# Sliding-window layer: rescheduled bias evacuation of the key/value and query projections and rescheduled key copy on ScalarE and VectorE

A Trainium2 kernel in raw Bass, reviewed for correctness before it was run.

## The reference

~~~python
import math
import jax
import jax.numpy as jnp
from jax import lax
import numpy as np
D_MODEL = 2048
BATCH = 1
SEQ = 256
DEPTH = 2
ROPE_THETA = 10000.0
RMS_EPS = 1e-6
DIFF_SUBLN_EPS = 1e-5
A_HEAD_DIM = 128
A_HEADS = D_MODEL // 256
A_WIDTH = A_HEADS * A_HEAD_DIM
MOBA_BLOCK = 256
MOBA_TOPK = 3
MOBA_Q_CHUNK = 64
B_HEAD_DIM = 128
B_HEADS = D_MODEL // 512
B_WIDTH = 2 * B_HEADS * B_HEAD_DIM
DENSE_Q_BLOCK = 128
EVEN_IN = 3 * A_WIDTH + 3 * B_WIDTH
EVEN_OUT = A_WIDTH + B_WIDTH
C_HEAD_DIM = 64
C_Q_HEADS = D_MODEL // C_HEAD_DIM
C_KV_HEADS = C_Q_HEADS // 8
C_WINDOW = 128
C_Q_WIDTH = C_Q_HEADS * C_HEAD_DIM
C_KV_WIDTH = C_KV_HEADS * C_HEAD_DIM
ODD_IN = C_Q_WIDTH + 2 * C_KV_WIDTH
FFN_HIDDEN = -(-8 * D_MODEL // (3 * 256)) * 256
N_EVEN = (DEPTH + 1) // 2
N_ODD = DEPTH // 2
N_MOD = 6
kernel_name = "hybrid_moba_diff_swa_adaln_trunk"
def rms_norm(x, w=None, eps=RMS_EPS):
    xf = x.astype(jnp.float32)
    y = xf * lax.rsqrt(jnp.mean(xf * xf, axis=-1, keepdims=True) + eps)
    if w is not None:
        y = y * w.astype(jnp.float32)
    return y.astype(x.dtype)
def rope_tables(seq, dim):
    pos = jnp.arange(seq, dtype=jnp.float32)
    inv_freq = ROPE_THETA ** (-jnp.arange(0, dim, 2, dtype=jnp.float32) / dim)
    ang = pos[:, None] * inv_freq[None, :]
    return jnp.cos(ang), jnp.sin(ang)
def apply_rope(x, cos, sin):
    xf = x.astype(jnp.float32)
    half = xf.shape[-1] // 2
    x1, x2 = xf[..., :half], xf[..., half:]
    out = jnp.concatenate([x1 * cos - x2 * sin, x2 * cos + x1 * sin], axis=-1)
    return out.astype(x.dtype)
def split_heads(t, n_heads, head_dim):
    bsz, seq, _ = t.shape
    return t.reshape(bsz, seq, n_heads, head_dim).transpose(0, 2, 1, 3)
def merge_heads(t):
    bsz, nh, seq, dh = t.shape
    return t.transpose(0, 2, 1, 3).reshape(bsz, seq, nh * dh)
def lambda_init_fn(layer):
    return 0.8 - 0.6 * math.exp(-0.3 * layer)
def moba_attention(q, k, v):
    bsz, nh, seq, dh = q.shape
    nb = -(-seq // MOBA_BLOCK)
    padded = nb * MOBA_BLOCK
    if padded != seq:
        pad = ((0, 0), (0, 0), (0, padded - seq), (0, 0))
        q, k, v = jnp.pad(q, pad), jnp.pad(k, pad), jnp.pad(v, pad)
    topk = min(MOBA_TOPK, nb)
    n_chunks = padded // MOBA_Q_CHUNK
    scale = dh ** -0.5
    kb = k.reshape(bsz, nh, nb, MOBA_BLOCK, dh)
    vb = v.reshape(bsz, nh, nb, MOBA_BLOCK, dh)
    k_mean = jnp.mean(kb.astype(jnp.float32), axis=3)
    q_chunks = jnp.moveaxis(q.reshape(bsz, nh, n_chunks, MOBA_Q_CHUNK, dh), 2, 0)
    b_idx = jnp.arange(bsz)[:, None, None, None]
    h_idx = jnp.arange(nh)[None, :, None, None]
    blk_ids = jnp.arange(nb)
    q_offs = jnp.arange(MOBA_Q_CHUNK)
    k_offs = jnp.arange(MOBA_BLOCK)
    def one_chunk(args):
        qi, ci = args
        q_pos = ci * MOBA_Q_CHUNK + q_offs
        own = (ci * MOBA_Q_CHUNK) // MOBA_BLOCK
        gate = jnp.einsum('bhqd,bhnd->bhqn', qi.astype(jnp.float32), k_mean)
        gate = jnp.where(blk_ids < own, gate, -jnp.inf)
        _, sel = lax.top_k(gate, topk)
        sel_valid = sel < own
        k_sel = kb[b_idx, h_idx, sel]
        v_sel = vb[b_idx, h_idx, sel]
        s_sel = jnp.einsum('bhqd,bhqjkd->bhqjk', qi, k_sel).astype(jnp.float32) * scale
        s_sel = jnp.where(sel_valid[..., None], s_sel, -jnp.inf)
        k_own = lax.dynamic_index_in_dim(kb, own, axis=2, keepdims=False)
        v_own = lax.dynamic_index_in_dim(vb, own, axis=2, keepdims=False)
        s_own = jnp.einsum('bhqd,bhkd->bhqk', qi, k_own).astype(jnp.float32) * scale
        k_pos = own * MOBA_BLOCK + k_offs
        s_own = jnp.where(k_pos[None, :] <= q_pos[:, None], s_own, -jnp.inf)
        logits = jnp.concatenate(
            [s_sel.reshape(bsz, nh, MOBA_Q_CHUNK, topk * MOBA_BLOCK), s_own], axis=-1)
        p = jax.nn.softmax(logits, axis=-1).astype(v.dtype)
        p_sel = p[..., :topk * MOBA_BLOCK].reshape(bsz, nh, MOBA_Q_CHUNK, topk, MOBA_BLOCK)
        p_own = p[..., topk * MOBA_BLOCK:]
        return (jnp.einsum('bhqjk,bhqjkd->bhqd', p_sel, v_sel)
                + jnp.einsum('bhqk,bhkd->bhqd', p_own, v_own))
    out = lax.map(one_chunk, (q_chunks, jnp.arange(n_chunks)))
    out = jnp.moveaxis(out, 0, 2).reshape(bsz, nh, padded, dh)
    return out[:, :, :seq]
def diff_attention(q, k, v, lam):
    bsz, n2, seq, dh = q.shape
    nh = n2 // 2
    n_blocks = seq // DENSE_Q_BLOCK
    scale = dh ** -0.5
    k_pos = jnp.arange(seq)
    q_offs = jnp.arange(DENSE_Q_BLOCK)
    q_blocks = jnp.moveaxis(q.reshape(bsz, n2, n_blocks, DENSE_Q_BLOCK, dh), 2, 0)
    def one_block(args):
        qi, bi = args
        q_pos = bi * DENSE_Q_BLOCK + q_offs
        s = jnp.einsum('bhqd,bhkd->bhqk', qi, k).astype(jnp.float32) * scale
        s = jnp.where(k_pos[None, :] <= q_pos[:, None], s, -jnp.inf)
        p = jax.nn.softmax(s, axis=-1).reshape(bsz, nh, 2, DENSE_Q_BLOCK, seq)
        w = (p[:, :, 0] - lam * p[:, :, 1]).astype(v.dtype)
        return jnp.einsum('bhqk,bhkd->bhqd', w, v)
    out = lax.map(one_block, (q_blocks, jnp.arange(n_blocks)))
    return jnp.moveaxis(out, 0, 2).reshape(bsz, nh, seq, v.shape[-1])
def sliding_window_sink_attention(q, k, v, sinks):
    bsz, n_q, seq, dh = q.shape
    n_kv = k.shape[1]
    grp = n_q // n_kv
    n_blocks = seq // C_WINDOW
    scale = dh ** -0.5
    pad = ((0, 0), (0, 0), (C_WINDOW, 0), (0, 0))
    kp, vp = jnp.pad(k, pad), jnp.pad(v, pad)
    q_blocks = jnp.moveaxis(q.reshape(bsz, n_kv, grp, n_blocks, C_WINDOW, dh), 3, 0)
    sink_logits = sinks.astype(jnp.float32).reshape(1, n_kv, grp, 1, 1)
    q_offs = jnp.arange(C_WINDOW)
    k_offs = jnp.arange(2 * C_WINDOW)
    def one_block(args):
        qi, bi = args
        kw = lax.dynamic_slice_in_dim(kp, bi * C_WINDOW, 2 * C_WINDOW, axis=2)
        vw = lax.dynamic_slice_in_dim(vp, bi * C_WINDOW, 2 * C_WINDOW, axis=2)
        q_pos = bi * C_WINDOW + q_offs
        k_pos = (bi - 1) * C_WINDOW + k_offs
        rel = q_pos[:, None] - k_pos[None, :]
        mask = (rel >= 0) & (rel < C_WINDOW) & (k_pos[None, :] >= 0)
        s = jnp.einsum('bkgqd,bksd->bkgqs', qi, kw).astype(jnp.float32) * scale
        s = jnp.where(mask, s, -jnp.inf)
        sink = jnp.broadcast_to(sink_logits, s.shape[:-1] + (1,))
        p = jax.nn.softmax(jnp.concatenate([s, sink], axis=-1), axis=-1)[..., :-1]
        return jnp.einsum('bkgqs,bksd->bkgqd', p.astype(v.dtype), vw)
    out = lax.map(one_block, (q_blocks, jnp.arange(n_blocks)))
    return jnp.moveaxis(out, 0, 3).reshape(bsz, n_q, seq, dh)
def even_mixer(h, w_in, w_out, lam_vecs, subln_w, lambda_init, cos_r, sin_r):
    proj = h @ w_in
    splits = [A_WIDTH, 2 * A_WIDTH, 3 * A_WIDTH,
              3 * A_WIDTH + B_WIDTH, 3 * A_WIDTH + 2 * B_WIDTH]
    aq, ak, av, bq, bk, bv = jnp.split(proj, splits, axis=-1)
    aq = apply_rope(split_heads(aq, A_HEADS, A_HEAD_DIM), cos_r, sin_r)
    ak = apply_rope(split_heads(ak, A_HEADS, A_HEAD_DIM), cos_r, sin_r)
    av = split_heads(av, A_HEADS, A_HEAD_DIM)
    ya = moba_attention(aq, ak, av)
    bq = apply_rope(split_heads(bq, 2 * B_HEADS, B_HEAD_DIM), cos_r, sin_r)
    bk = apply_rope(split_heads(bk, 2 * B_HEADS, B_HEAD_DIM), cos_r, sin_r)
    bv = split_heads(bv, B_HEADS, 2 * B_HEAD_DIM)
    lv = lam_vecs.astype(jnp.float32)
    lam = (jnp.exp(jnp.sum(lv[0] * lv[1])) - jnp.exp(jnp.sum(lv[2] * lv[3]))
           + lambda_init)
    yb = diff_attention(bq, bk, bv, lam)
    yb = rms_norm(yb, subln_w, DIFF_SUBLN_EPS) * (1.0 - lambda_init)
    y = jnp.concatenate([merge_heads(ya), merge_heads(yb)], axis=-1)
    return y @ w_out
def odd_mixer(h, w_in, b_in, w_out, b_out, sinks, cos_r, sin_r):
    proj = h @ w_in + b_in
    q, k, v = jnp.split(proj, [C_Q_WIDTH, C_Q_WIDTH + C_KV_WIDTH], axis=-1)
    q = apply_rope(split_heads(q, C_Q_HEADS, C_HEAD_DIM), cos_r, sin_r)
    k = apply_rope(split_heads(k, C_KV_HEADS, C_HEAD_DIM), cos_r, sin_r)
    v = split_heads(v, C_KV_HEADS, C_HEAD_DIM)
    y = sliding_window_sink_attention(q, k, v, sinks)
    return merge_heads(y) @ w_out + b_out
def swiglu(h, w_in, w_out):
    gate, up = jnp.split(h @ w_in, 2, axis=-1)
    return (jax.nn.silu(gate) * up) @ w_out
def setup_inputs(seed: int = 0) -> dict:
    key = jax.random.key(seed)
    ks = jax.random.split(key, 17)
    def nrm(k, shape, s):
        return jax.random.normal(k, shape, jnp.float32) * s
    return {
        "x": nrm(ks[0], (BATCH, SEQ, D_MODEL), 1.0),
        "c": nrm(ks[1], (BATCH, D_MODEL), 1.0),
        "ada_w": nrm(ks[2], (DEPTH, D_MODEL, N_MOD * D_MODEL), 0.5 * D_MODEL ** -0.5),
        "ada_b": nrm(ks[3], (DEPTH, N_MOD * D_MODEL), 0.02),
        "ab_w_in": nrm(ks[4], (N_EVEN, D_MODEL, EVEN_IN), D_MODEL ** -0.5),
        "ab_w_out": nrm(ks[5], (N_EVEN, EVEN_OUT, D_MODEL), EVEN_OUT ** -0.5),
        "diff_lambda": nrm(ks[6], (N_EVEN, 4, B_HEAD_DIM), 0.1),
        "diff_subln": 1.0 + nrm(ks[7], (N_EVEN, 2 * B_HEAD_DIM), 0.02),
        "swa_w_in": nrm(ks[8], (N_ODD, D_MODEL, ODD_IN), D_MODEL ** -0.5),
        "swa_b_in": nrm(ks[9], (N_ODD, ODD_IN), 0.02),
        "swa_w_out": nrm(ks[10], (N_ODD, C_Q_WIDTH, D_MODEL), C_Q_WIDTH ** -0.5),
        "swa_b_out": nrm(ks[11], (N_ODD, D_MODEL), 0.02),
        "swa_sinks": nrm(ks[12], (N_ODD, C_Q_HEADS), 0.5),
        "ffn_w_in": nrm(ks[13], (DEPTH, D_MODEL, 2 * FFN_HIDDEN), D_MODEL ** -0.5),
        "ffn_w_out": nrm(ks[14], (DEPTH, FFN_HIDDEN, D_MODEL), FFN_HIDDEN ** -0.5),
        "final_norm": 1.0 + nrm(ks[15], (D_MODEL,), 0.02),
    }
def reference(x, c, ada_w, ada_b, ab_w_in, ab_w_out, diff_lambda, diff_subln,
              swa_w_in, swa_b_in, swa_w_out, swa_b_out, swa_sinks,
              ffn_w_in, ffn_w_out, final_norm):
    seq = x.shape[1]
    cos_ab, sin_ab = rope_tables(seq, A_HEAD_DIM)
    cos_c, sin_c = rope_tables(seq, C_HEAD_DIM)
    cond = jax.nn.silu(c.astype(jnp.float32)).astype(x.dtype)
    for layer in range(DEPTH):
        mod = cond @ ada_w[layer] + ada_b[layer]
        sh1, sc1, g1, sh2, sc2, g2 = jnp.split(mod[:, None, :], N_MOD, axis=-1)
        h = rms_norm(x) * (1.0 + sc1) + sh1
        i = layer // 2
        if layer % 2 == 0:
            y = even_mixer(h, ab_w_in[i], ab_w_out[i], diff_lambda[i], diff_subln[i],
                           lambda_init_fn(layer), cos_ab, sin_ab)
        else:
            y = odd_mixer(h, swa_w_in[i], swa_b_in[i], swa_w_out[i], swa_b_out[i],
                          swa_sinks[i], cos_c, sin_c)
        x = x + g1 * y
        h = rms_norm(x) * (1.0 + sc2) + sh2
        x = x + g2 * swiglu(h, ffn_w_in[layer], ffn_w_out[layer])
    return rms_norm(x, final_norm)
_drawn_inputs = setup_inputs
def setup_inputs(seed=0):
    import zlib
    import numpy as np
    out = dict(_drawn_inputs(seed))
    spreads = {}
    factors = {'diff_subln': 8.0,
     'swa_b_in': 8.0,
     'swa_b_out': 8.0,
     'swa_sinks': 8.0,
     'final_norm': 2.741}
    for name, (base, spread) in spreads.items():
        noise = np.random.default_rng([zlib.crc32(name.encode()), seed]).standard_normal(out[name].shape)
        drawn = base * np.exp(spread * noise) if base else spread * noise
        out[name] = jnp.asarray(drawn.astype(out[name].dtype))
    for name, factor in factors.items():
        out[name] = (out[name] * factor).astype(out[name].dtype)
    return out
~~~

## The kernel before

This version passed the check below.

Parts that the change does not touch are left out, as marked.

~~~python
from contextlib import ExitStack
import numpy as np
import concourse.bass as bass
from concourse import mybir
ALU = mybir.AluOpType
ACT = mybir.ActivationFunctionType
F32 = mybir.dt.float32
F32R = mybir.dt.float32r
BF16 = mybir.dt.bfloat16
AX_X = mybir.AxisListType.X
ds = bass.ds
P = 128
D = 2048
SEQ = 256
TT = SEQ // P
NT = 512
KT = D // P
NB = D // NT
HID = 5632
HB = 256
ADA_COLS = 6 * D
RAW = 4
PAIRS = 4
ADA_RAW = 2
START_TILES = 32
START_SLOTS = 4
SPLITS = (16, 16, 12)
LAMBDA_INIT = 0.2
RMS_EPS = 1e-6
SUBLN_EPS = 1e-5
MASKED = -1e30
LO_CREDIT = 2 * RAW
USED_CREDIT = PAIRS
ADA_CREDIT = START_SLOTS
EVAC_CREDIT = 2
HT_CREDIT = 2
# ... lines 37 to 74 left out
MODS_AT = {1: 10, 2: 12, 3: 13}
GATES_AT = (9, 11, 12, 14)
AB_PE = {0: "scores", 4: "pT01", 6: "pT23", 8: "out", 11: "yT"}
AB_ACT = {4: "exps", 8: "copy0", 10: "copy2", 12: "norm", 15: "hi"}
AB_DVE = {3: "v", 4: "tops", 5: "recip", 8: "copy1", 10: "copy3", 12: "y", 15: "lo"}
TAIL_PE = {0: "scores", 4: "pT01", 6: "out", 9: "yT"}
TAIL_ACT = {4: "exps", 8: "copy0", 10: "norm", 13: "hi"}
TAIL_DVE = {3: "v", 4: "tops", 5: "recip", 8: "copy1", 10: "y", 13: "lo"}
C_PE = {0: "scores", 3: "pT01", 4: "pT23", 6: "out", 7: "yT"}
C_ACT = {4: "exps", 7: "copy0", 8: "copy2", 11: "hi"}
C_DVE = {4: "tops", 6: "recip", 7: "copy1", 8: "copy3", 10: "y", 11: "lo"}
C_UNITS = 8
AB_LATER = (0, 5, 1, 0)
AB_Q_AT = (1, 17, 13, 12)
AB_K_AT = (2, 22, 20, 20)
AB0_SLOT = (1, 0, 2)
C_LAST = 8 * 5 + 12
AB_OUT_ORDER = [(b, p) for b in range(2) for p in range(6)] + [(b, p) for b in range(2) for p in (6, 7)] + \
               [(b, p) for b in range(2, 4) for p in range(8)]
C_OUT_ORDER = [(b, p) for b in range(4) for p in range(4)] + [(b, p) for b in range(4) for p in range(4, 8)]
AB_OUT_DONE = [AB_OUT_ORDER.index((b, 7)) + 1 for b in range(4)]
AHEAD = PAIRS
# ... lines 97 to 100 left out
def kernel_program(nc, T):
# ... lines 102 to 105 left out
    START = phase(1, 0, 0, START_TILES // 4)
    AB0 = phase(1, 3, 8, 0, src="ab_in", evacs=2)
    AB_IN = phase(3, 3, 8, 3, src="ab_in", src0=12, evacs=2)
    AB_OUT = phase(1, 4, 8, 3, src="ab_out")
    FFN = []
    C_KV = C_Q = C_OUT = None
    for layer in range(2):
# ... lines 113 to 121 left out
        if layer == 0:
            C_KV = phase(1, 1, 8, 1, src="swa_in")
            C_Q = phase(4, 1, 8, 0, src="swa_in", src0=4)
            C_OUT = phase(1, 4, 8, 0, src="swa_out", evacs=8)
    assert chain[-1].ada0 == 48
    with ExitStack() as ctx:
        def sb(name, shape, dt=F32):
            return ctx.enter_context(nc.sbuf_tensor(name, shape, dt))
        def sem(name):
            return ctx.enter_context(nc.semaphore(name))
# ... lines 132 to 165 left out
        ps = ctx.enter_context(nc.psum_tensor("ps", [P, 8 * 512], F32))
# ... lines 167 to 236 left out
        qT_copied = sem("qT_copied")
        kT_done = sem("kT_done")
        kT_copied = sem("kT_copied")
        scores_done = sem("scores_done")
# ... lines 241 to 255 left out
        CONSTS = 8
# ... lines 257 to 310 left out
        def _(pool):
# ... lines 312 to 322 left out
            for c in range(5):
                if c == 0:
                    pool.wait_ge(xT_done, 8)
                else:
                    pool.wait_ge(evacuated, EVAC_CREDIT + C_KV.block0 + c)
                pool.dma_start(bias_c, T["swa_b_in"][c].partition_broadcast(P)).then_inc(bias_landed, 16)
            for n in range(NB):
# ... lines 330 to 335 left out
        def _(act):
# ... lines 337 to 384 left out
            def copy_kT(u):
                act.wait_ge(kT_done, u + 1)
                nc.scalar.activation(kT, bank(6, 2).rearrange("p (h s) -> p h s", h=4), ACT.Copy).then_inc(kT_copied, 1)
            def copy_v(u):
# ... lines 389 to 440 left out
                act.wait_ge(x0T_done, j + 1)
                for k in range(2):
                    kt = 2 * j + k
                    o = ps[:, (6 + j % 2) * 512 + k * SEQ:(6 + j % 2) * 512 + (k + 1) * SEQ]
                    last = nc.scalar.activation(o, o, ACT.Identity, bias=mod[:, 0, 0, kt:kt + 1],
                                                scale=mod[:, 0, 1, kt:kt + 1])
                last.then_inc(x0m_done, 1)
                act.wait_ge(x0m_done, j + 1)
                nc.scalar.activation(xT_hi[:, 2 * j:2 * j + 2, :], bank(6 + j % 2).rearrange("p (k s) -> p k s", k=2),
                                     ACT.Copy).then_inc(x0h_done, 1)
            copy_v(0)
            act.wait_ge(s_setup, 1)
            nc.scalar.activation(lam[:, 2:4], lam[:, 0:2], ACT.Exp).then_inc(lam_exp, 1)
            def ab_stage(stage, u, kind):
                if stage == "exps":
                    exps(u, 128 ** -0.5, probs)
                if stage == "copy0":
                    copy_pT(probs[:, 0, :], heads_before(u, kind) + 1)
                if stage == "copy2" and kind == "A":
                    copy_pT(probs[:, 2, :], heads_before(u, kind) + 3)
                if stage == "norm" and kind == "B":
                    sub_norm(u)
                if stage == "hi":
                    y_hi(u, 4 * u, 4, 6)
            def ab(i, prev):
                for n in range(24):
                    hi(AB_IN, i - 1, n)
                    ab_stage(AB_ACT.get(n - AB_LATER[i]), i - 1, prev)
                    if n == 2 and i > 1:
                        copy_kT(i - 1)
                        copy_v(i - 1)
                    if i == 1 and n == 5:
                        copy_qT(0)
                        copy_kT(0)
                    if n == AB_Q_AT[i] + 4:
                        copy_qT(i)
            ab(1, "A")
            ab(2, "A")
            ab(3, "B")
            for n in range(32):
                hi(AB_OUT, 0, n)
                if n == 0:
                    copy_kT(3)
                    copy_v(3)
                ab_stage(TAIL_ACT.get(n), 3, "B")
                if n in (19, 21, 29):
                    j = (19, 21, 29).index(n)
                    square(j, EVAC_CREDIT + AB_OUT.block0 + j + 1)
            def root_table():
                nc.scalar.activation(early_root[:, :], ssq[:, 2:4], ACT.Sqrt)
            def to_norm(n, ph, nxt):
                root_table()
                hi(nxt, 0, 0)
                hi(nxt, 0, 1)
                square(NB - 1, EVAC_CREDIT + ph.block0 + ph.n * ph.evacs, n).then_inc(ssq_done, 1)
                norm(n)
                norm_out(n, nxt)
            def ffn(layer):
                h0 = 22 * layer
                def silu_step(ph, h0, j, b):
                    blk = ph.block0 + j
                    act.wait_ge(pair_used, USED_CREDIT + 2 * ph.quad0 + 8 * (j + 1))
                    act.wait_ge(evacuated, blk + 1)
                    nc.scalar.activation(silu[:, b, :, :],
                                         bank(2 * b, 2).rearrange("p (t n) -> p t n", t=TT)[:, :, 0:HB],
                                         ACT.Silu).then_inc(silu_done, 1)
                def hidden_hi(h0, j, b):
                    act.wait_ge(hidT_done, HT_CREDIT + h0 + j + 1)
                    nc.scalar.activation(hT_hi[:, ds(2 * j, 2), :], bank(4 + b).rearrange("p (k s) -> p k s", k=2),
                                         ACT.Copy).then_inc(hTh_done, 1)
                for s, (fin, fout) in enumerate(FFN[layer]):
                    def body(i, first=False):
                        for b in range(2):
                            for p in range(8):
                                if not (first and s == 0 and b == 0 and p < AHEAD):
                                    hi(fin, i, 8 * b + p)
                                if first and b == 0:
                                    continue
                                if p == 3:
                                    silu_step(fin, h0, 2 * i + b - 1, 1 - b)
                                if p == 5:
                                    hidden_hi(h0, 2 * i + b - 1, 1 - b)
                    body(0, True)
                    repeat(act, 1, fin.n, body)
                    def out_body(i, first=False):
                        for b in range(2):
                            for p in range(fout.pairs):
                                hi(fout, i, b * fout.pairs + p)
                                if first and b == 0:
                                    if p == 3:
                                        silu_step(fin, h0, 2 * fin.n - 1, 1)
                                    if p == 5:
                                        hidden_hi(h0, 2 * fin.n - 1, 1)
                                elif s == 2 and p == 5:
                                    square(2 * i + b - 1, EVAC_CREDIT + fout.block0 + 2 * i + b)
                    out_body(0, True)
                    repeat(act, 1, fout.n, out_body)
                    h0 += 2 * fin.n
            to_norm(1, AB_OUT, FFN[0][0][0])
            ffn(0)
            to_norm(2, FFN[0][2][1], C_KV)
            for p in range(AHEAD, 8):
                hi(C_KV, 0, p)
            def c_stages(g):
                for w in range(C_UNITS):
                    u, stage = 4 + w, C_ACT.get(g - c_base(w))
                    pr = probs_c[w % 2]
                    if stage == "exps":
                        exps(u, 64 ** -0.5, pr, c=True)
                    if stage == "copy0":
                        copy_pT(pr[:, 0, :], heads_before(u, "C") + 1)
                    if stage == "copy2":
                        copy_pT(pr[:, 2, :], heads_before(u, "C") + 3)
                    if stage == "hi":
                        y_hi(u, 2 * w, 2, 3)
                if g == 9:
                    act.wait_ge(kT_done, 5)
                    nc.scalar.activation(kT_c[:, 0:4, :], bank(4, 2).rearrange("p (g s) -> p g s", g=4), ACT.Copy)
                    nc.scalar.activation(kT_c[:, 4:8, :], bank(6, 2).rearrange("p (g s) -> p g s", g=4),
                                         ACT.Copy).then_inc(kT_copied, 1)
                for c in range(4):
                    for half, at in ((0, 6), (1, 10)):
                        if g == 8 * (c + 1) + at:
                            act.wait_ge(qT_done, 5 + 2 * c + half)
                            nc.scalar.activation(qT[:, 2 * half:2 * half + 2, :],
                                                 bank(2).rearrange("p (h s) -> p h s", h=2), ACT.Copy).then_inc(qT_copied, 1)
            for c in range(4):
                for p in range(8):
                    hi(C_Q, c, p)
                    c_stages(8 * c + p)
            for n in range(32):
                hi(C_OUT, 0, n)
                c_stages(32 + n)
                if n in (25, 29):
                    square((n - 25) // 4, EVAC_CREDIT + C_OUT.block0 + 5 + (n - 25) // 4)
            square(2, EVAC_CREDIT + C_OUT.block0 + 7)
            to_norm(3, C_OUT, FFN[1][0][0])
            ffn(1)
            root_table()
            square(NB - 1, EVAC_CREDIT + chain[-1].block0 + 4, 4).then_inc(ssq_done, 1)
            norm(4)
        @block.vector
        def _(dve):
            tt = nc.vector.tensor_tensor
            stt = nc.vector.scalar_tensor_tensor
            def lo(ph, i, p):
                dve.wait_ge(hi_ready, ph.pair(i, p) + 1)
                tt(w_lo[:, p % PAIRS, :, :], raw[:, (p // 2) % RAW, 2 * (p % 2):2 * (p % 2) + 2, :],
                   w_hi[:, p % PAIRS, :, :].bitcast(F32), ALU.subtract).then_inc(lo_ready, 1)
            def tile(slot, q):
                nc.vector.scalar_tensor_tensor(
                    out=ada_slot[slot], in0=ada_slot[slot], scalar=1.0, in1=cond[:, :], op0=ALU.mult, op1=ALU.mult,
                    accum_out=mod_row[:, ds(q, 1)]).then_inc(ada_done, 1)
            def ada(ph, i, a):
                dve.wait_ge(ada_landed[a % ADA_RAW], 16 * ph.ada_fills(i, a))
                tile(a % ADA_RAW, ph.ada_tile(i, a))
            def start_tile(m):
                dve.wait_ge(ada_landed[m % START_SLOTS], 16 * (m // START_SLOTS + 1))
                tile(m % START_SLOTS, (1 - m % 2) * KT + m // 2)
            def ada_behind(ph, i, p):
                for a in ph.ada_steps(p):
                    ada(ph, i, a)
            def with_bias(layer, vec, n):
                dve.drain()
                tt(mod[:, layer, vec:vec + n, :], mod[:, layer, vec:vec + n, :], ada_bias[:, layer, vec:vec + n, :],
                   ALU.add).then_inc(mods_ready, 1)
            def gate_row(n):
                dve.wait_ge(gate_spread, n + 1)
                nc.vector.tensor_copy(gate[:, :], bank(4, 4)).then_inc(gate_copied, 1)
                dve.drain()
            def norm(n, meanwhile=None):
                dve.wait_ge(ssq_done, n + 1)
                nc.vector.tensor_reduce(ssq[:, 0:2], squares[:, :, :], AX_X, ALU.add)
                dve.drain()
                nc.vector.tensor_scalar(ssq[:, 2:4], ssq[:, 0:2], 1.0 / D, RMS_EPS, ALU.mult, ALU.add).then_inc(ms_done, 1)
                if meanwhile:
                    meanwhile()
                dve.wait_ge(root_done, n + 1)
                nc.vector.reciprocal(rstd[:, 0:2], rstd[:, 2:4]).then_inc(rstd_done, 1)
                dve.drain()
                if n in (0, 4):
                    return
                for c in range(4):
                    for t in range(TT):
                        last = nc.vector.tensor_scalar(xn[:, t, c * NT:(c + 1) * NT], x[:, t, c * NT:(c + 1) * NT],
                                                       rstd[:, t:t + 1], None, ALU.mult)
                    last.then_inc(xn_done, 1)
            def norm_out(n, nxt):
                shift, scale = mod[:, n // 2, 3 * (n % 2), :], mod[:, n // 2, 3 * (n % 2) + 1, :]
                def modulate(c):
                    dve.wait_ge(xT_done, 4 * (n - 1) + c + 1)
                    for k in range(2, 4):
                        kt = 4 * c + k
                        o = ps[:, kt * SEQ:(kt + 1) * SEQ]
                        last = nc.vector.tensor_scalar(o, o, scale[:, kt:kt + 1], shift[:, kt:kt + 1], ALU.mult, ALU.add)
                    last.then_inc(mod_dve, 1)
                def rest(c):
                    dve.wait_ge(xh_done, 4 * (n - 1) + c + 1)
                    tt(xT_lo[:, 4 * c:4 * c + 4, :], bank(2 * c, 2).rearrange("p (k s) -> p k s", k=4),
                       xT_hi[:, 4 * c:4 * c + 4, :].bitcast(F32), ALU.subtract).then_inc(xl_done, 1)
                dve.drain()
                modulate(0)
                modulate(1)
                rest(0)
                modulate(2)
                rest(1)
                lo(nxt, 0, 2)
                lo(nxt, 0, 3)
                modulate(3)
                rest(2)
                rest(3)
            def rope(dst, src, table, t, heads, d):
                half = d // 2
                cos = table[:, t, 0, :].unsqueeze(1)
                sin = table[:, t, 1, :].unsqueeze(1)
                tmp = rope_t[:, 0:heads * d].rearrange("p (h d) -> p h d", h=heads)
                tt(tmp[:, :, 0:half], src[:, :, half:d], sin[:, :, 0:half].broadcast_to([P, heads, half]), ALU.mult)
                tt(tmp[:, :, half:d], src[:, :, 0:half], sin[:, :, half:d].broadcast_to([P, heads, half]), ALU.mult)
                tt(dst, src, cos.broadcast_to([P, heads, d]), ALU.mult)
                dve.drain()
                last = tt(dst, dst, tmp, ALU.add)
                return last
            def ab_rope(i, b):
                if i:
                    dve.wait_ge(pair_used, AB_IN.used(i - 1, b))
                else:
                    dve.wait_ge(pair_used, USED_CREDIT + AB0.pair(0, 22 + b))
                dst, slot = nat_k if b else nat, (i + b) % 2 if i else AB0_SLOT[b]
                for t in range(TT):
                    last = rope(dst[:, t, :].rearrange("p (h d) -> p h d", h=4),
                                bank(2 * slot + t).rearrange("p (h d) -> p h d", h=4), rope_ab, t, 4, 128)
# ... lines 672 to 772 left out
            def ab_stage(stage, u, kind):
                B = kind == "B"
# ... lines 775 to 795 left out
                        tt(lam[:, 0:1], lam[:, 3:4], lam[:, 2:3], ALU.subtract)
                        dve.drain()
                        nc.vector.tensor_scalar(lam[:, 0:1], lam[:, 0:1], -LAMBDA_INIT, None, ALU.add)
                    if i == 3 and n == 4:
                        with_bias(0, 2, 1)
                    if n == 11:
                        ab_rope(i, 0)
                    if n == 19:
                        ab_rope(i, 1)
                    ada_behind(AB_IN, i - 1, n)
            def update(j, b, used, last=False):
                dve.wait_ge(pair_used, used)
                src = bank(2 * b, 2).rearrange("p (t n) -> p t n", t=TT)
                if not last:
                    tt(upd, src, gate[:, ds(j * NT, NT)].unsqueeze(1).broadcast_to([P, TT, NT]), ALU.mult)
                    dve.drain()
                    xs = x[:, :, ds(j * NT, NT)]
                    tt(xs, xs, upd, ALU.add).then_inc(evacuated, 1)
                    return
                for t in range(TT):
                    tt(upd[:, t, :], src[:, t, :], gate[:, ds(j * NT, NT)], ALU.mult)
                dve.drain()
                for t in range(TT):
                    xs = x[:, t, ds(j * NT, NT)]
                    tt(xs, xs, upd[:, t, :], ALU.add).then_inc((x_half, evacuated)[t], 1)
            ab_rope(0, 0)
            ab_rope(0, 1)
            ab(1, "A")
            ab(2, "A")
            ab(3, "B")
            for n in range(32):
                lo(AB_OUT, 0, n)
                ab_stage(TAIL_DVE.get(n), 3, "B")
                if n == 16:
                    gate_row(0)
                if n in (17, 19, 27):
                    j = (17, 19, 27).index(n)
                    dve.drain()
                    update(j, j % 2, USED_CREDIT + AB_OUT.pair(0, AB_OUT_DONE[j]))
                ada_behind(AB_OUT, 0, n)
            def to_norm(n, nxt, last, mods):
                lo(nxt, 0, 0)
                lo(nxt, 0, 1)
                last()
                norm(n, lambda: with_bias(*mods))
                norm_out(n, nxt)
            def ffn(layer):
                h0 = 22 * layer
                def gated(ph, h0, j, b):
                    dve.wait_ge(silu_done, h0 + j + 1)
                    dve.wait_ge(hidT_done, h0 + j + 1)
                    tt(hid[:, b, :, :], bank(2 * b, 2).rearrange("p (t n) -> p t n", t=TT)[:, :, HB:2 * HB],
                       silu[:, b, :, :], ALU.mult).then_inc(evacuated, 1)
                def hidden_lo(h0, j, b):
                    dve.wait_ge(hTh_done, h0 + j + 1)
                    tt(hT_lo[:, ds(2 * j, 2), :], bank(4 + b).rearrange("p (k s) -> p k s", k=2),
                       hT_hi[:, ds(2 * j, 2), :].bitcast(F32), ALU.subtract).then_inc(hTl_done, 1)
                for s, (fin, fout) in enumerate(FFN[layer]):
                    def body(i, first=False):
                        for b in range(2):
                            for p in range(8):
                                n = 8 * b + p
                                if not (first and s == 0 and n < AHEAD):
                                    lo(fin, i, n)
                                if p == 3 and not (first and b == 0):
                                    gated(fin, h0, 2 * i + b - 1, 1 - b)
                                if p == 5 and not (first and b == 0):
                                    hidden_lo(h0, 2 * i + b - 1, 1 - b)
                                if first and s and n == 3:
                                    update(NB - 1, 1, USED_CREDIT + 2 * fin.quad0)
                                ada_behind(fin, i, n)
                    def used(j):
                        return USED_CREDIT + 2 * fout.quad0 + fout.pairs * (j + 1)
                    def out_body(i, first=False):
                        for b in range(2):
                            for p in range(fout.pairs):
                                lo(fout, i, b * fout.pairs + p)
                                if first and b == 0:
                                    if p == 3:
                                        gated(fin, h0, 2 * fin.n - 1, 1)
                                    if p == 5:
                                        hidden_lo(h0, 2 * fin.n - 1, 1)
                                    if s == 0 and p == 4:
                                        with_bias(layer, 5, 1)
                                elif p == 3:
                                    if first and s == 0:
                                        gate_row(1 + 2 * layer)
                                    update(2 * i + b - 1, 1 - b, used(2 * i + b - 1))
                                ada_behind(fout, i, b * fout.pairs + p)
                    body(0, True)
                    repeat(dve, 1, fin.n, body)
                    out_body(0, True)
                    repeat(dve, 1, fout.n, out_body)
                    h0 += 2 * fin.n
            to_norm(1, FFN[0][0][0], lambda: update(NB - 1, 1, USED_CREDIT + AB_OUT.pair(0, 32), last=True), (0, 3, 2))
            ffn(0)
            to_norm(2, C_KV, lambda: update(NB - 1, 1, USED_CREDIT + 2 * C_KV.quad0, last=True), (1, 0, 3))
            nc.vector.memset(work[:, 0:2048], 0.0)
            for p in range(8):
                if p >= AHEAD:
                    lo(C_KV, 0, p)
                ada_behind(C_KV, 0, p)
            def biased(ph, i, c):
                dve.wait_ge(pair_used, ph.used(i, 0))
                dve.wait_ge(bias_landed, 16 * (c + 1))
                tt(q_c, bank(2 if c == 0 else 0, 2).rearrange("p (t n) -> p t n", t=TT),
                   bias_c.unsqueeze(1).broadcast_to([P, TT, NT]), ALU.add).then_inc(evacuated, 1)
                dve.drain()
            def c_keys():
                for t in range(TT):
                    rope(k_c[:, t, :, 0, 0:64], q_c[:, t, 0:256].rearrange("p (h d) -> p h d", h=4), rope_c, t, 4, 64)
                    dve.drain()
                    nc.vector.tensor_copy(k_c[:, t, :, 1, 64:128], k_c[:, t, :, 0, 0:64])
                nc.vector.tensor_copy(v_c, q_c[:, :, 256:512]).then_inc(roped, 1)
            def c_stages(g):
                for w in range(C_UNITS):
                    u, stage = 4 + w, C_DVE.get(g - c_base(w))
                    pr = probs_c[w % 2]
                    if stage == "tops":
                        tops(u, 64 ** -0.5, c_at=4 * w)
                    if stage == "recip":
                        recip(u, w % 2, c=True)
                    if stage == "copy1":
                        copy_pT(pr[:, 1, :], heads_before(u, "C") + 2, 2)
                    if stage == "copy3":
                        copy_pT(pr[:, 3, :], heads_before(u, "C") + 4, 2)
                    if stage == "y":
                        y_out(u, "C", w % 2)
                    if stage == "lo":
                        y_lo(u, 2 * w, 2, 3)
                if g == 2:
                    biased(C_KV, 0, 0)
                for c in range(4):
                    if g == 8 * (c + 1) + 2:
                        biased(C_Q, c, c + 1)
                    if g == 8 * (c + 1) + 3:
                        for t in range(TT):
                            last = rope(nat[:, t, :].rearrange("p (h d) -> p h d", h=8),
                                        q_c[:, t, :].rearrange("p (h d) -> p h d", h=8), rope_c, t, 8, 64)
                            if t == 0:
                                dve.drain()
                        last.then_inc(roped, 1)
                if g == 3:
                    c_keys()
            for c in range(4):
                for p in range(8):
                    lo(C_Q, c, p)
                    c_stages(8 * c + p)
            def first_half(b):
                dve.wait_ge(pair_used, USED_CREDIT + C_OUT.pair(0, 4 * b + 4))
                dve.wait_ge(bo_landed, 16 * (b + 1))
                dve.drain()
                tt(half_c[b], bank(0, 2).rearrange("p (t n) -> p t n", t=TT),
                   bias_o.unsqueeze(1).broadcast_to([P, TT, NT]), ALU.add).then_inc(evacuated, 1)
            def both_halves(b):
                dve.wait_ge(pair_used, USED_CREDIT + C_OUT.pair(0, 4 * b + 20))
                h = half_c[b]
                dve.drain()
                tt(h, bank(2 * (b % 2), 2).rearrange("p (t n) -> p t n", t=TT), h, ALU.add)
                dve.drain()
                if b < 3:
                    tt(h, h, gate[:, ds(b * NT, NT)].unsqueeze(1).broadcast_to([P, TT, NT]), ALU.mult)
                    dve.drain()
                    xs = x[:, :, ds(b * NT, NT)]
                    tt(xs, xs, h, ALU.add).then_inc(evacuated, 1)
                    return
                for t in range(TT):
                    tt(h[:, t, :], h[:, t, :], gate[:, ds(b * NT, NT)], ALU.mult)
                dve.drain()
                for t in range(TT):
                    xs = x[:, t, ds(b * NT, NT)]
                    tt(xs, xs, h[:, t, :], ALU.add).then_inc((x_half, evacuated)[t], 1)
            for n in range(32):
                lo(C_OUT, 0, n)
                if n in (6, 10, 14, 18):
                    first_half((n - 6) // 4)
                c_stages(32 + n)
                if n == 20:
                    gate_row(2)
                if n in (22, 26, 30):
                    both_halves((n - 22) // 4)
            to_norm(3, FFN[1][0][0], lambda: both_halves(3), (1, 3, 2))
            ffn(1)
            update(NB - 1, 1, USED_CREDIT + 2 * (chain[-1].quad0 + chain[-1].n * chain[-1].quads), last=True)
            norm(4)
            dve.wait_ge(final_landed, 16)
            for n in range(4):
                t, half = n // 2, slice(n % 2 * (D // 2), (n % 2 + 1) * (D // 2))
                stt(out=xn[:, t, half], in0=x[:, t, half], scalar=rstd[:, t:t + 1], in1=gate[:, half],
                    op0=ALU.mult, op1=ALU.mult).then_inc(xn_done, 1)
        @block.tensor
        def _(pe):
            mm = nc.tensor.matmul
            def tr(out, in_):
                return nc.tensor.transpose(out, in_, ident[:, :])
            def pair(ph, i, b, p, slot, hi, lo, q=None, ps0=0, ps1=None):
                q = b * ph.pairs + p if q is None else q
                ps1 = ph.pairs if ps1 is None else ps1
                pe.wait_ge(lo_ready, LO_CREDIT + ph.pair(i, q) + 1)
                for k in range(2):
                    kt = 2 * p + k
                    for t in range(TT):
                        out = bank(2 * slot + t)
                        tok = slice(t * P, (t + 1) * P)
                        mm(out, hi[:, kt, tok], w_hi[:, q % PAIRS, k, :], start=(kt == 2 * ps0), stop=False)
                        mm(out, hi[:, kt, tok], w_lo[:, q % PAIRS, k, :], start=False, stop=False)
                        last = mm(out, lo[:, kt, tok], w_hi[:, q % PAIRS, k, :], start=False,
                                  stop=(kt == 2 * ps1 - 1))
                last.then_inc(pair_used, 1)
            def spread_gate(n, vec):
                pe.wait_ge(mods_ready, GATES_AT[n])
                for c in range(KT):
                    last = tr(ps[:, 4 * 512 + c * P:4 * 512 + (c + 1) * P],
                              mod[:, vec // 6, vec % 6, c:c + 1].broadcast_to([P, P]))
                last.then_inc(gate_spread, 1)
            def norm_blocks(n, blocks):
                for c in blocks:
                    pe.wait_ge(xn_done, 4 * n + c + 1)
                    for k in range(4):
                        kt = 4 * c + k
                        for t in range(TT):
                            last = tr(ps[:, kt * SEQ + t * P:kt * SEQ + (t + 1) * P], xn[:, t, kt * P:(kt + 1) * P])
                    last.then_inc(xT_done, 1)
            def first_blocks(j):
                pe.wait_ge(xn_done, j // 2 + 1)
                if j >= 2:
                    pe.wait_ge(x0l_done, j - 1)
                for k in range(2):
                    kt, at = 2 * j + k, (6 + j % 2) * 512 + k * SEQ
                    for t in range(TT):
                        last = tr(ps[:, at + t * P:at + (t + 1) * P], xn[:, t, kt * P:(kt + 1) * P])
                last.then_inc(x0T_done, 1)
            def q_transposes(i):
                pe.wait_ge(roped, 2 * i + 1)
                for h in range(4):
                    for t in range(TT):
                        last = tr(ps[:, 4 * 512 + h * SEQ + t * P:4 * 512 + h * SEQ + (t + 1) * P],
                                  nat[:, t, h * P:(h + 1) * P])
                last.then_inc(qT_done, 1)
            def k_transposes(i):
                pe.wait_ge(roped, 2 * i + 2)
                for h in range(4):
                    for t in range(TT):
                        last = tr(ps[:, 6 * 512 + h * SEQ + t * P:6 * 512 + h * SEQ + (t + 1) * P],
                                  nat_k[:, t, h * P:(h + 1) * P])
                last.then_inc(kT_done, 1)
            def scores(q, k, prev_mask):
                for h in range(4):
                    s0 = ps[:, 6 * 512 + h * P:6 * 512 + (h + 1) * P]
                    s1 = 4 * 512 + h * SEQ
                    mm(s0, ident_b[:, :], mask_own[:, :], start=True, stop=False)
                    mm(s0, q(h)[:, 0:P], k(h)[:, 0:P], start=False, stop=True)
# ... lines 1048 to 1081 left out
            def ab_stage(stage, u, kind):
                B = kind == "B"
# ... lines 1084 to 1189 left out
            norm_blocks(2, range(4))
            blocks(C_KV, xT_hi, xT_lo, slot=1, x_at=2)
            def c_key_transposes():
                pe.wait_ge(roped, 9)
                for k in range(8):
                    for t in range(TT):
                        last = tr(ps[:, 4 * 512 + k * SEQ + t * P:4 * 512 + k * SEQ + (t + 1) * P],
                                  k_c[:, t, k // 2, k % 2, :])
                last.then_inc(kT_done, 1)
            def c_stages(g, part=0):
                for w in range(C_UNITS):
# ... lines 1201 to 1244 left out
            for c in range(4):
                for p in range(8):
                    if p == 0:
                        if c:
                            c_stages(8 * c, 1)
                        pe.wait_ge(evacuated, C_Q.block(c, 0) + (2 if c else 1))
                    pair(C_Q, c, 0, p, 0, xT_hi, xT_lo)
                    c_stages(8 * c + p, 0 if c == 0 or p else 2)
            for n, (b, p) in enumerate(C_OUT_ORDER):
# ... lines 1254 to 1320 left out
def kernel(**inputs):
# ... lines 1322 to 1325 left out
    T = {k: nc.dram_tensor(f"in_{k}", v.shape, F32, kind="ExternalInput").ap() for k, v in arrays.items()}
    T["out"] = nc.dram_tensor("out", (SEQ, D), F32, kind="ExternalOutput").ap()
# ... lines 1328 to 1333 left out
~~~

## The change

The change loosens the coupling between engines while the odd layer's query projection runs. ScalarE copies the transposed keys out of banks 4 to 7 two pairs later, so it can keep splitting weights instead of waiting on TensorE. VectorE evacuates each projection block with its bias before the attention stages of the same step, which releases banks 0 and 1 to TensorE sooner. An explicit `kT_done` wait before the first query rope replaces the ordering that the earlier key copy used to supply.

~~~diff
--- before.py
+++ after.py
@@ -552,9 +552,9 @@
                     if stage == "copy2":
                         copy_pT(pr[:, 2, :], heads_before(u, "C") + 3)
                     if stage == "hi":
                         y_hi(u, 2 * w, 2, 3)
-                if g == 9:
+                if g == 11:
                     act.wait_ge(kT_done, 5)
                     nc.scalar.activation(kT_c[:, 0:4, :], bank(4, 2).rearrange("p (g s) -> p g s", g=4), ACT.Copy)
                     nc.scalar.activation(kT_c[:, 4:8, :], bank(6, 2).rearrange("p (g s) -> p g s", g=4),
                                          ACT.Copy).then_inc(kT_copied, 1)
@@ -907,8 +907,12 @@
                     dve.drain()
                     nc.vector.tensor_copy(k_c[:, t, :, 1, 64:128], k_c[:, t, :, 0, 0:64])
                 nc.vector.tensor_copy(v_c, q_c[:, :, 256:512]).then_inc(roped, 1)
             def c_stages(g):
+                if g == 2:
+                    biased(C_KV, 0, 0)
+                if g % 8 == 2 and g > 8:
+                    biased(C_Q, g // 8 - 1, g // 8)
                 for w in range(C_UNITS):
                     u, stage = 4 + w, C_DVE.get(g - c_base(w))
                     pr = probs_c[w % 2]
                     if stage == "tops":
@@ -922,14 +926,12 @@
                     if stage == "y":
                         y_out(u, "C", w % 2)
                     if stage == "lo":
                         y_lo(u, 2 * w, 2, 3)
-                if g == 2:
-                    biased(C_KV, 0, 0)
                 for c in range(4):
-                    if g == 8 * (c + 1) + 2:
-                        biased(C_Q, c, c + 1)
                     if g == 8 * (c + 1) + 3:
+                        if c == 0:
+                            dve.wait_ge(kT_done, 5)
                         for t in range(TT):
                             last = rope(nat[:, t, :].rearrange("p (h d) -> p h d", h=8),
                                         q_c[:, t, :].rearrange("p (h d) -> p h d", h=8), rope_c, t, 8, 64)
                             if t == 0:
~~~

## The check

The check is the build for the chip, then a run in the instruction-level simulator with its race detector on. The run must end, and the outputs must be finite and agree with the reference within bounds. The ways it can end:

A. it passes
B. a data race: two accesses to the same memory (SBUF, PSUM or DRAM) that nothing orders, a PSUM bank conflict among them
C. a semaphore race: a wait that different increments can meet, or an increment or clear that is not ordered with a wait and can change what the wait sees
D. deadlock or hang: instructions wait on each other for ever, whether the build finds the cycle, the simulator stops, or the run times out
E. NaN or inf turns up in an output or on the way
F. wrong values: finite, but they differ from the reference by more than the check allows
G. a read of memory that was never written or still holds another tile's data, or an access out of bounds
H. the build refuses the kernel: no space, an operand or instruction that the hardware rules do not allow, or a check of the builder such as low-precision accumulation
I. the chip stops the program with an error

## The review, before the run

**Key copy on ScalarE, `g == 9` to `g == 11`.** The copy waits for `kT_done` 5, which `c_key_transposes` signals on TensorE.
- The old version waited at step 9 and passed. TensorE pair 8 needs VectorE's evacuation at step 10, which needs `hi` 10 from ScalarE. So the key transposes must come before TensorE's wait for pair 8, and waiting at step 11 cannot close a cycle.
- The first query copy on ScalarE is at g = 14, still after the key copy in program order. Any scores that need `qT` therefore still follow `kT_c`.
- Between steps 9 and 11 the visible PSUM traffic of the other engines is the projection in banks 0 and 1. Banks 4 to 7 stay with the keys.

**New `dve.wait_ge(kT_done, 5)` at g = 11.** Formerly `lo` 10 and `lo` 11 waited on `hi_ready` values issued after ScalarE's key wait, so the rope into `nat` was ordered behind the key transposes. The explicit wait restores that. Four AB units give `kT_done` 4 and the C transposes give 5, so the value is reachable.

**`q_c` reuse at g = 10.** `c_keys` ends with `tensor_copy(v_c, q_c...)` at g = 3 without a drain. VectorE then issues `lo` 4 to 7. TensorE pair 7 waits for `lo` 7, and `biased` waits for pair 7 through `pair_used`. The overwrite is ordered without the key copy.

**`biased` ahead of the stages.** At step 8i+10 it waits for pair 8i+7, which TensorE issues after its stages up to 8i+6. By the tables, TensorE needs VectorE results at most three steps later (`yT` at 7 against `y` at 10). That reaches step 8i+9 at most, so the order is safe for i = 0 to 3.

**Which steps call `biased`.** This is the place that deserves the least trust. The old test was `g == 8 * (c + 1) + 2` inside `for c in range(4)`, giving g = 10, 18, 26 and 34 only. The new test is `if g % 8 == 2 and g > 8`, with no upper bound.

VectorE calls `c_stages` with g = 0 to 31 in the `C_Q` loop. It then calls `c_stages(32 + n)` for n = 0 to 31 in the `C_OUT` loop, so g runs to 63. The calls are now:
- g = 10, 18, 26, 34: `biased(C_Q, 0..3, 1..4)`, as before.
- g = 42: `biased(C_Q, 4, 5)`.
- g = 50: `biased(C_Q, 5, 6)`.
- g = 58: `biased(C_Q, 6, 7)`.

`C_Q = phase(4, ...)` has four blocks, so the last three calls name blocks that do not exist. At g = 42, `ph.used(4, 0)` should be plain count arithmetic. It would ask for eight pairs beyond `C_Q`, which `C_OUT` supplies, so that wait is probably met.

The next line is `dve.wait_ge(bias_landed, 16 * (c + 1))` with c = 5, which asks for 96. GpSimd loads the bias in `for c in range(5)`, each load adding 16, so `bias_landed` ends at 80. The later loop over `NB` loads the output bias, for which VectorE waits on `bo_landed`. No visible line takes `bias_landed` past 80.

VectorE therefore stops at C_OUT step n = 10. No later `lo` is issued. TensorE runs out of `lo_ready`, `pair_used` stops, and ScalarE's `hi` stalls on its four-slot ring. Nothing can release the wait.

If hidden code did raise `bias_landed`, the extra `evacuated` increments and reads of banks 0 and 1 would spoil the C_OUT accounting instead. The name and the loop make that unlikely.

**Shapes, dtypes, numerics.** The arithmetic is untouched. No new tile or operand form appears, so the build has little to refuse. No race is visible before g = 42.

Chances: A 2%, B 2%, C 1%, D 92%, E 0.5%, F 1%, G 0.5%, H 0.5%, I 0.5%.

Forecast: D

## The result

The version deadlocked.

~~~text
DeadlockException: Deadlock detected!
simulate(): machine quiescent with 28 timeline(s) still parked — deadlock:
  core 0 I-13406: parked on DeviceAcquire { device: Engine { engine: PE, component: WAIT_STAGE }, role: OTHER, parts: DeviceParts { mask: 65535, mode: 0 } }
  core 0 I-13406: parked on SemWait { wait: SyncWait { sync_type: semaphore, id: 162, ant_name: Some("y_done"), wait_mode: sem_ge_imm, wait_value: Some(10), wait_reg: None }, receive_overhead_ns: 29 }
  core 0 I-13407: parked on DeviceAcquire { device: Engine { engine: PE, component: WAIT_STAGE }, role: OTHER, parts: DeviceParts { mask: 65535, mode: 0 } }
  core 0 I-13408: parked on DeviceAcquire { device: Engine { engine: PE, component: WAIT_STAGE }, role: OTHER, parts: DeviceParts { mask: 65535, mode: 0 } }
  core 0 I-13409: parked on DeviceAcquire { device: Engine { engine: PE, component: WAIT_STAGE }, role: OTHER, parts: DeviceParts { mask: 65535, mode: 0 } }
  core 0 I-13411: parked on DeviceAcquire { device: Engine { engine: PE, component: WAIT_STAGE }, role: OTHER, parts: DeviceParts { mask: 65535, mode: 0 } }
  core 0 I-13412: parked on DeviceAcquire { device: Engine { engine: PE, component: WAIT_STAGE }, role: OTHER, parts: DeviceParts { mask: 65535, mode: 0 } }
  core 0 I-13413: parked on DeviceAcquire { device: Engine { engine: PE, component: WAIT_STAGE }, role: OTHER, parts: DeviceParts { mask: 65535, mode: 0 } }
  core 0 I-13415: parked on DeviceAcquire { device: Engine { engine: PE, component: WAIT_STAGE }, role: OTHER, parts: DeviceParts { mask: 65535, mode: 0 } }
  core 0 I-1347: parked on SemWait { wait: SyncWait { sync_type: semaphore, id: 118, ant_name: Some("lo_ready"), wait_mode: sem_ge_imm, wait_value: Some(452), wait_reg: None }, receive_overhead_ns: 0 }
  core 0 I-1949: parked on SemWait { wait: SyncWait { sync_type: semaphore, id: 120, ant_name: Some("evacuated"), wait_mode: sem_ge_imm, wait_value: Some(56), wait_reg: None }, receive_overhead_ns: 8 }
  core 0 I-3566: parked on SemWait { wait: SyncWait { sync_type: semaphore, id: 163, ant_name: Some("yT_done"), wait_mode: sem_ge_imm, wait_value: Some(10), wait_reg: None }, receive_overhead_ns: 8 }
  core 0 I-3568: parked on DeviceAcquire { device: Engine { engine: Activation, component: WAIT_STAGE }, role: OTHER, parts: DeviceParts { mask: 65535, mode: 0 } }
  core 0 I-3570: parked on DeviceAcquire { device: Engine { engine: Activation, component: WAIT_STAGE }, role: OTHER, parts: DeviceParts { mask: 65535, mode: 0 } }
  core 0 I-6594: parked on 
~~~

## The repair

A later version passed the same check. Against the failing version:

~~~diff
--- before.py
+++ after.py
@@ -904,19 +904,19 @@
             def c_keys():
                 for t in range(TT):
                     rope(k_c[:, t, :, 0, 0:64], q_c[:, t, 0:256].rearrange("p (h d) -> p h d", h=4), rope_c, t, 4, 64)
                     dve.drain()
                     nc.vector.tensor_copy(k_c[:, t, :, 1, 64:128], k_c[:, t, :, 0, 0:64])
                 nc.vector.tensor_copy(v_c, q_c[:, :, 256:512]).then_inc(roped, 1)
             def c_stages(g):
                 if g == 2:
                     biased(C_KV, 0, 0)
-                if g % 8 == 2 and g > 8:
+                if g in (10, 18, 26, 34):
                     biased(C_Q, g // 8 - 1, g // 8)
                 for w in range(C_UNITS):
                     u, stage = 4 + w, C_DVE.get(g - c_base(w))
                     pr = probs_c[w % 2]
                     if stage == "tops":
                         tops(u, 64 ** -0.5, c_at=4 * w)
                     if stage == "recip":
                         recip(u, w % 2, c=True)
                     if stage == "copy1":
~~~

## Why

**The fault.** The old VectorE code called `biased(C_Q, c, c + 1)` under `g == 8 * (c + 1) + 2` with c from 0 to 3, so only at g = 10, 18, 26 and 34. The change replaced this with `if g % 8 == 2 and g > 8`, which has no upper end.

VectorE calls the same `c_stages` again in the `C_OUT` loop as `c_stages(32 + n)`, so g reaches 63. The test therefore also holds at g = 42, 50 and 58. At g = 42 the call is `biased(C_Q, 4, 5)`, a fifth block of a phase that has four.

**The wait that cannot be met.** With c = 5, `dve.wait_ge(bias_landed, 16 * (c + 1))` asks for 96. GpSimd loads `bias_c` in `for c in range(5)`, 16 per load, so the total is 80. No visible line adds more.

**Order of events.**
- At n = 10 VectorE runs `lo(C_OUT, 0, 10)`, then `first_half(1)`, then `c_stages(42)`. It stops in `biased`, which now stands before the unit stages of that step.
- By its name and its place in the tables, `y_done` is raised by VectorE's `y` stage. TensorE is parked on `y_done` 10. VectorE would reach that stage only after the call at g = 42.
- The `yT_done` 10 waiter stands next to Activation entries and is one link further on. It waits for the transposes that TensorE has not issued.

This is a chain ending in a count nobody will supply, rather than a closed cycle.

**Two values place VectorE.** Some phase definitions are left out, so these counts use the visible loops and `SPLITS`.
- Pairs before `C_OUT` are 24 + 72 + 32 + 264 + 8 + 32 = 432. After `lo` for n = 0 to 10, `lo_ready` is 8 + 443 = 451. The parked wait for 452 lacks exactly `lo` n = 11.
- Evacuations before `C_OUT` are 2 + 6 + 4 + 34 + 1 + 4 = 51. With the credit of 2 and two `first_half` calls, `evacuated` is 55. The parked wait for 56 shows that the stray `biased` did not reach its own increment.

**Which wait inside `biased`.** The first one, `pair_used` through `ph.used(4, 0)`, should need eight `C_OUT` pairs.
- The unit behind `y_done` 10 has its VectorE `y` stage at base + 10, and that is no earlier than g = 42. Its base is therefore at least 32.
- ScalarE's `hi` stage for the same unit is at base + 11, so at n = 11 or later. `hi` n = 11 reuses the slot of pair n = 7, so that pair had been used.
- If the `yT_done` 10 waiter is ScalarE in that `hi` stage, as the entries beside it suggest, the first wait was met, and `bias_landed` is the one left.

**The repair.** It changes one line to `if g in (10, 18, 26, 34):`. The index `g // 8 - 1` then gives only 0 to 3, and the bias index 1 to 4, whose largest wait is 80. This removes the cause rather than quieting the check.

The rest of the change stays in the passing version and has nothing to do with the deadlock: ScalarE's key copy at `g == 11`, the new `dve.wait_ge(kT_done, 5)`, and the move of `biased` ahead of the stages. The move only means that the `y` stage of step 42, if there is one, falls behind the stuck call.

**Not settled.** The message is cut off before any line that names VectorE's own wait, and `used`, `c_base` and `y_out` are left out. The 96 against 80 comes from the code, not from the tool.

## On a chip

It would do harm on a chip too: VectorE would wait on a semaphore that never reaches 96, and the execute would end in a timeout. This rests on the code's counts and on the Trainium skill's "Debugging Trainium Hangs", which lists unsatisfiable semaphore waits as a cause of hangs; it was not run on a chip.

## The review in hindsight

The review was right in letter and cause. The deciding step was to list every g for which `if g % 8 == 2 and g > 8` holds over both callers of `c_stages`, and then to set 16 * 6 = 96 against the 80 that `for c in range(5)` supplies.

One detail of the aftermath does not match the message. The review wrote "TensorE runs out of `lo_ready`" and "ScalarE's `hi` stalls on its four-slot ring". The message shows TensorE parked on `y_done` 10, and a waiter beside the Activation entries parked on `yT_done` 10. The unit stages stopped both engines before the weight ring did. The review had the needed fact, since it noted that TensorE needs VectorE's `y` about three steps ahead, but did not apply it to the stuck step.

It also left open whether the `pair_used` wait was met ("probably met"). The message's `yT_done` wait, read with the stage tables, supports that it was.

## What to carry to other kernels

When a bounded test such as `g == 8 * (c + 1) + 2` with c in a fixed range becomes a modulus, list every value that each caller passes and mark where the new test holds and the old one did not. A step function shared by two loops needs this for both. For each extra call, compare the semaphore value it waits for with the total its producer ever adds.
